# A change to a kernel

A Trainium2 kernel in raw Bass. Each change is traced through the code before it is run; then its result is given, and at the end why.

## The inputs

From the reference program:

~~~python
D_MODEL = 1024
BATCH = 1
SEQ = 512
DEPTH = 1
N_META = 16
M_HEADS = 4
M_HEAD_DIM = D_MODEL // 8
M_WIDTH = M_HEADS * M_HEAD_DIM
M_CHUNK = 64
CONV_WIDTH = 4
A_HEADS = 8
A_HEAD_DIM = D_MODEL // 16
A_WIDTH = A_HEADS * A_HEAD_DIM
KV_RANK = D_MODEL // 8
IDX_HEADS = 4
IDX_DIM = 64
IDX_SCALE = (IDX_HEADS * IDX_DIM) ** -0.5
TOPK_MAX = 256
Q_BLOCK = 128
REL_BUCKETS = 32
REL_MAX_EXACT = 16
REL_MAX_DIST = 128
N_EXPERTS = 16
N_GROUPS = 4
TOPK_EXPERTS = 2
D_EXPERT = D_MODEL // 2
DN_ALPHA = (2 * DEPTH) ** 0.25
DN_BETA = (8 * DEPTH) ** -0.25
IN_SPLITS = (M_WIDTH, M_WIDTH, M_WIDTH, M_WIDTH, M_HEADS, M_HEADS,
             A_WIDTH, KV_RANK, IDX_HEADS * IDX_DIM, IDX_DIM, IDX_HEADS,
             D_MODEL, D_MODEL)
N_IN = sum(IN_SPLITS)
kernel_name = 'hybrid_mlstm_dsa_moe_deepnorm'
_drawn_inputs = setup_inputs
def setup_inputs(seed: int = 0) -> dict:
    key = jax.random.key(seed)
    ks = jax.random.split(key, 26)
    nrm = lambda k, shape, s: jax.random.normal(k, shape, jnp.float32) * s
    gain = lambda k, shape: 1.0 + nrm(k, shape, 0.02)
    L, D, E = DEPTH, D_MODEL, N_EXPERTS
    b_if = jnp.concatenate([nrm(ks[5], (L, M_HEADS), 0.1),
                            jnp.linspace(3.0, 6.0, M_HEADS)[None] + nrm(ks[6], (L, M_HEADS), 0.1)], axis=-1)
    return {
        'x': nrm(ks[0], (BATCH, SEQ, D), 1.0),
        'meta_tokens': nrm(ks[1], (N_META, D), 1.0),
        'ln_in_g': gain(ks[2], (D,)),
        'ln_in_b': nrm(ks[3], (D,), 0.02),
        'w_in': nrm(ks[4], (L, D, N_IN), D ** -0.5),
        'conv_w': nrm(ks[7], (L, CONV_WIDTH, 2 * M_WIDTH), CONV_WIDTH ** -0.5),
        'b_if': b_if,
        'mnorm_g': gain(ks[8], (L, M_WIDTH)),
        'kv_norm_g': gain(ks[9], (L, KV_RANK)),
        'w_uk': nrm(ks[10], (L, A_HEADS, KV_RANK, A_HEAD_DIM), KV_RANK ** -0.5),
        'w_uv': nrm(ks[11], (L, A_HEADS, KV_RANK, A_HEAD_DIM), KV_RANK ** -0.5),
        'w_branch_m': nrm(ks[12], (L, M_WIDTH, D), M_WIDTH ** -0.5),
        'w_branch_a': nrm(ks[13], (L, A_WIDTH, D), A_WIDTH ** -0.5),
        'w_out': nrm(ks[14], (L, D, D), D ** -0.5 * DN_BETA),
        'ln1_g': gain(ks[15], (L, D)),
        'ln1_b': nrm(ks[16], (L, D), 0.02),
        'w_router': nrm(ks[17], (D, E), D ** -0.5),
        'b_router': nrm(ks[18], (E,), 0.01),
        'w_gate': nrm(ks[19], (L, E, D, D_EXPERT), D ** -0.5),
        'w_up': nrm(ks[20], (L, E, D, D_EXPERT), D ** -0.5),
        'w_down': nrm(ks[21], (L, E, D_EXPERT, D), D_EXPERT ** -0.5 * DN_BETA),
        'ln2_g': gain(ks[22], (L, D)),
        'ln2_b': nrm(ks[23], (L, D), 0.02),
        'rel_bias': nrm(ks[24], (REL_BUCKETS, A_HEADS), 0.2),
    }
def setup_inputs(seed=0):
    import zlib
    import numpy as np
    out = dict(_drawn_inputs(seed))
    spreads = {}
    factors = {'mnorm_g': 4.464, 'kv_norm_g': 4.53, 'ln2_g': 2.823, 'ln2_b': 2.909}
    for name, (base, spread) in spreads.items():
        noise = np.random.default_rng([zlib.crc32(name.encode()), seed]).standard_normal(out[name].shape)
        drawn = base * np.exp(spread * noise) if base else spread * noise
        out[name] = jnp.asarray(drawn.astype(out[name].dtype))
    for name, factor in factors.items():
        out[name] = (out[name] * factor).astype(out[name].dtype)
    return out
~~~

## The kernel

This version passes the check below. Parts that the changes do not touch are left out, as marked.

~~~python
import math
from contextlib import ExitStack
import numpy as np
import concourse.bass as bass
from concourse import mybir
F32 = mybir.dt.float32
F32R = mybir.dt.float32r
F16 = mybir.dt.float16
BF16 = mybir.dt.bfloat16
I32 = mybir.dt.int32
U32 = mybir.dt.uint32
ALU = mybir.AluOpType
ACT = mybir.ActivationFunctionType
AX = mybir.AxisListType
P = 128
D = 1024
KC = D // P
S = 512
TT = S // P
META = 16
T = META + S
MH = 4
# ... lines 23 to 29 left out
NE, GROUPS, EG = 16, 4, 4
GW = 32
F = 512
# ... lines 33 to 40 left out
UNIT = 2048
RAW, SPL = 3, 2
MU = 6
MR, MS = 12, 3
TILES_E = S // P
LISTS = TILES_E * NE
NO_TOKEN = 2 * S
STRIP = T
HALF = T // 2
# ... lines 50 to 63 left out
def bcast_rows(ap, n, offset=0):
    return bass.AP(tensor=ap.tensor, offset=ap.offset + offset, ap=[[0, P], [1, n]])
def build(nc, a, onehot, router_const, entries, no_token, slot_numbers, out, h_dram, table_row, negm_row, table_dram, h1_dram, list_dram, y_dram, zero_rows):
    w_in = a["w_in"][0].rearrange("(c p) n -> p c n", p=P)
    with ExitStack() as ctx:
        base = 16640
        def at(name, shape, dtype, kb):
            return nc.alloc_sbuf_tensor_at(name, shape, dtype, offset=base + int(kb * 1024))
        def sem(name):
            return ctx.enter_context(nc.semaphore(name))
# ... lines 74 to 84 left out
        ident = little("ident", [P, P])
# ... lines 86 to 104 left out
        u_tok = little("u_tok", [P, TT + 1, MH])
# ... lines 106 to 117 left out
        total2 = little("total2", [P, TT])
        negmu2 = little("negmu2", [P, TT])
        spread2 = little("spread2", [P, TT])
# ... lines 121 to 126 left out
        rstd1 = little("rstd1", [P, TT])
# ... lines 128 to 131 left out
        weight = little("weight", [P, 2, TT])
# ... lines 133 to 141 left out
        A0 = 62.0
        hT_hi = at("hT_hi", [P, KC, T], F32R, A0)
        hT_lo = at("hT_lo", [P, KC, T], F32R, A0 + 16.5)
        kT = at("kT", [P, MH, T], F32, A0 + 34)
        qT = at("qT", [P, MH, T], F32, A0 + 42.5)
        v_ext = at("v_ext", [P, TT + 1, MH, P + 1], F32, A0 + 51)
        oT = at("oT", [P, MH, S], F32, A0 + 61.5)
        khT = at("khT", [P, AH // 2, T], F32, A0 + 69.5)
        gbc = at("gbc", [P, D], F32, A0 + 69.5)
        bbc = at("bbc", [P, D], F32, A0 + 73.5)
        xm = at("xm", [META, D], F32, A0 + 77.5)
# ... lines 153 to 157 left out
        xn = at("xn", [P, TT, D], F32, A0 + 94)
# ... lines 159 to 165 stand in the diff
        score = at("score", [P, S], F32, A0 + 116.5625)
        smallT = at("smallT", [P, T], F32, A0 + 118.625)
        c_tok = at("c_tok", [P, TT + 1, R], F32, A0 + 120.75)
        cT = at("cT", [P, T], F32, A0 + 123.25)
        mask = at("mask", [P, (TT * (TT + 1) // 2) * P], BF16, A0 + 125.5)
        rows = at("rows", [P, 3, T], F32, A0 + 128)
        negm = at("negm", [P, MH, S], F32, A0 + 134.25)
# ... lines 173 to 193 left out
        h1 = at("h1", [P, TT, D], F32, A0 + 120.5)
# ... lines 195 to 209 left out
        m_hi = [at(f"m_hi{i}", [P, UNIT], F32R, x) for i, x in enumerate((A0 + 8, A0 + 16, A0 + 24))]
        m_lo = [at(f"m_lo{i}", [P, UNIT], F32R, x) for i, x in enumerate((0, 8, 16))]
# ... lines 212 to 215 left out
        hid = at("hid", [P, F], F32, 38)
        hd_hi = at("hd_hi", [P, F // P, P], F32R, 40)
        hd_lo = at("hd_lo", [P, F // P, P], F32R, 42)
        ye = [at(f"ye{i}", [P, D], F32, x) for i, x in enumerate((44, 52))]
        o_xe = at("o_xe", [P, KC, P], F32, 28)
        o_hd = at("o_hd", [P, F // P, P], F32, 40)
        y1 = at("y1", [P, TT, D], F32, A0 + 32)
# ... lines 223 to 229 stand in the diff
        e_scale = at("e_scale", [P, 1], F32, A0 + 144.5 + 1 / 16)
        yl_hi = at("yl_hi", [P, D], F32R, 52)
        yl_lo = at("yl_lo", [P, D], F32R, 32)
        g2 = at("g2", [P, D], F32, A0 + 80)
        b2 = at("b2", [P, D], F32, A0 + 84)
        low = [ctx.enter_context(nc.psum_tensor(f"low{i}", [P, 1024], F32)) for i in range(2)]
        bank = [low[0][:, 0:512], low[0][:, 512:1024], low[1][:, 0:512], low[1][:, 512:1024]]
        wide = [ctx.enter_context(nc.psum_tensor(f"wide{i}", [P, 1024], F32)) for i in range(2)]
        bank += [wide[0][:, 0:512], wide[0][:, 512:1024], wide[1][:, 0:512], wide[1][:, 512:1024]]
        names = """
# ... lines 240 to 246 left out
            wt_done widx_ready idx_done relu_ready relu_used mask_ready
            m_ready ut_done ut_ready
             silu_done conv_done kh_done kh_out vm_done vm_out
            negm_stored negm_loaded st_done md_ready d_ready w_ready
            hn_ready hnt_done hm_ready
# ... lines 252 to 264 stand in the diff
        RS_LATENT, RS_HEADS, RS_1, RS_2 = TT + 1, TT + 2, TT + 2 + MH, 2 * TT + 2 + MH
        x_loaded = [sem(f"x_loaded{i}") for i in range(TT + 1)]
# ... lines 267 to 276 left out
        U_GATE = len(units)
# ... lines 278 to 282 left out
        for half in range(2):
# ... lines 284 to 288 left out
        for half in range(2):
# ... lines 290 to 303 left out
        DOFF = [0, 512, 896, 1152, 1280]
# ... lines 305 to 317 left out
        def expert_unit(e, part):
# ... lines 319 to 322 left out
            half = a["w_down"][0][bass.ds(e, 1), :, (part % 2) * (D // 2):(part % 2 + 1) * (D // 2)]
# ... lines 324 to 330 left out
        def both_halves(t):
# ... lines 332 to 337 stand in the diff
                return bank[4 + i][:, 0:META + P * (qb + 1)]
            return wide[i % 2][:, 512 - META:512 + S]
        block = ctx.enter_context(nc.Block())
        @block.sync
        def _(sp):
            for i in range(TT):
                sp.dma_start(xn[:, i, :], a["x"][0, i * P:(i + 1) * P, :]).then_inc(x_loaded[i], 16)
            sp.dma_start(xm[:, :], a["meta_tokens"]).then_inc(x_loaded[TT], 16)
# ... lines 346 to 371 left out
            for u in range(RAW + 1, U_GATE):
# ... lines 373 to 378 left out
                elif u == 5:
                    sp.wait_ge(q["m_ready"], 1)
                    sp.dma_start(negm_row, rows[64:68, 2, META:T]).then_inc(q["negm_stored"], 16)
            load(U_GATE)
            sp.wait_ge(q["negm_stored"], 16)
            sp.wait_ge(q["kh_done"], AH // 2)
# ... lines 385 to 391 stand in the diff
                              ap=[[FX - 1, P], [1, STRIP]])
                sp.dma_start(strips[:, h, :], src).then_inc(q["strips_loaded"], 16)
            sp.dma_start(y_dram.rearrange("(a p) d -> a p d", p=P),
                         zero_rows.rearrange("(o p) d -> o p d", o=1).to_broadcast([2 * TT, P, D])).then_inc(q["load_late"], 16)
            for u in range(U_GATE + 3, NU):
                load(u)
                if u == U_BR + 2:
                    sp.wait_ge(q["heads_lo"], 2 * MH)
                    for i in range(TT):
                        sp.dma_start(h1[:, i, :], h_dram[i * P:(i + 1) * P, :]).then_inc(q["h_loaded"], 16)
            sp.dma_start(list_dram.rearrange("(p x) o -> p (x o)", p=P), no_token).then_inc(q["late_consts"], 16)
            sp.dma_start(brout[:, :], bcast_rows(a["b_router"], NE)).then_inc(q["late_consts"], 16)
            sp.dma_start(rconst[:, :], bcast_rows(router_const, 2 * NE + GROUPS)).then_inc(q["late_consts"], 16)
            sp.dma_start(count_up[:, :], bcast_rows(slot_numbers, P)).then_inc(q["late_consts"], 16)
            sp.dma_start(entry[:, :], entries).then_inc(q["late_consts"], 16)
            sp.wait_ge(q["const_done"], 5)
            sp.dma_start(wr[:, :, 0:NE], a["w_router"].rearrange("(c p) n -> p c n", p=P)).then_inc(q["late_consts"], 16)
            sp.dma_start(gb1[:, 0, :], a["ln1_g"][0].rearrange("(c p) -> p c", p=P), allow_slow_non_contiguous=True).then_inc(q["late_consts"], 16)
            sp.dma_start(gb1[:, 1, :], a["ln1_b"][0].rearrange("(c p) -> p c", p=P), allow_slow_non_contiguous=True).then_inc(q["late_consts"], 16)
            sp.dma_start(g1[:, :], bcast_rows(a["ln1_g"][0], D)).then_inc(q["late_consts"], 16)
            sp.dma_start(b1[:, :], bcast_rows(a["ln1_b"][0], D)).then_inc(q["late_consts"], 16)
            def m_load(e, part, slot):
                sp.dma_start(m_raw[slot][:, :].rearrange("p (c n) -> p c n", c=4), expert_unit(e, part)).then_inc(m_loaded[slot], 16)
# ... lines 415 to 425 left out
            with sp.Fori(1, MU * NE // MR - 1) as j:
                for slot in range(MR):
                    e, part = order[MR + slot]
# ... lines 429 to 434 left out
            sp.wait_ge(q["m_lo_ready"], MU * NE - MR + 7)
            sp.wait_ge(q["load_consts"], 16 * 3)
            sp.dma_start(g2[:, :], bcast_rows(a["ln2_g"][0], D)).then_inc(q["load_consts"], 16)
            sp.dma_start(b2[:, :], bcast_rows(a["ln2_b"][0], D)).then_inc(q["load_consts"], 16)
            def results_load():
                for i in range(TT):
                    sp.dma_start(y2[:, i, :], y_dram[S + i * P:S + (i + 1) * P, :]).then_inc(x_loaded[i], 16)
                    sp.dma_start(y1[:, i, :], y_dram[i * P:(i + 1) * P, :]).then_inc(x_loaded[i], 16)
            sp.wait_ge(q["all_scattered"], 1)
            sp.wait_ge(q["m_lo_ready"], MU * NE - MR + 4)
            results_load()
            sp.wait_ge(q["lists_ready"], 5)
# ... lines 447 to 453 stand in the diff
                    sp.wait_ge(q["o_free"], w + 1)
                    sp.sem_inc(q["passed"], 1)
                    for part in range(6):
# ... lines 457 to 466 stand in the diff
# ... lines 467 to 481 left out
            nc.gpsimd.tensor_copy(ident_b[:, :], ident[:, :]).then_inc(q["const_done"], 1)
# ... lines 483 to 499 left out
            step(nc.gpsimd.tensor_copy(fold[:, :], ident[:, 0:NE]))
            for g in range(1, P // GW):
                step(nc.gpsimd.tensor_tensor(fold[:, :], fold[:, :], ident[:, g * GW:g * GW + NE], ALU.add))
            nc.gpsimd.memset(rows[96:100, 2, :], 0.0).then_inc(q["const_done"], 1)
            pool.wait_ge(q["const_done"], 2)
# ... lines 505 to 507 left out
# ... lines 508 to 520 stand in the diff
                pool.wait_ge(q["rstd_ready"], RS_HEADS + h + 1)
            step(nc.gpsimd.memset(ones_f[:, :], 1.0))
            nc.gpsimd.memset(wr[:, :, :], 0.0).then_inc(q["const_done"], 1)
            pool.wait_ge(q["late_consts"], 16 * 10)
            pool.wait_ge(q["p_ready"], 4 * 2 * TT)
            for k in range(2):
                scaled = nc.gpsimd.tensor_tensor(wg[:, :, k * NE:(k + 1) * NE], wr[:, :, 0:NE],
                                                 gb1[:, k, :].rearrange("p (c o) -> p c o", o=1).to_broadcast([P, KC, NE]), ALU.mult)
                if k == 0:
                    step(scaled)
            scaled.then_inc(q["const_done"], 1)
# ... lines 532 to 613 left out
        def _(act):
# ... lines 615 to 738 left out
            act.wait_ge(q["const_done"], 3)
            for n in range(2):
                for t2 in range(2):
                    evac(B_V + 2 * n + t2, v_ext[:, 2 * t2:2 * t2 + 2, 2 * n:2 * n + 2, 0:P])
                split_hi(10 + n)
# ... lines 744 to 750 stand in the diff
            evac(B_O + 1, oT[:, 1, :], ACT.Sigmoid)
# ... lines 752 to 771 stand in the diff
                if h == 1:
# ... lines 773 to 777 left out
            nc.scalar.activation(c_meta[:, :].rearrange("p (i x) -> p i x", i=4), cT[:, 0:32].rearrange("p (o x) -> p o x", o=1).to_broadcast([P, 4, 32]),
                                 ACT.Copy).then_inc(q["side_out"], 1)
# ... lines 780 to 787 left out
            def exps(n):
                w = META + P * (n % TT + 1)
                for i in range(4):
                    slot = 4 * (n % 2) + i
                    act.wait_ge(q["l_ready"], 4 * n + i + 1)
                    nc.scalar.activation(prob[:, slot, 0:w], prob[:, slot, 0:w], ACT.Exp, scale=-1.0, bias=nmax[:, slot:slot + 1],
                                         accum_out=psums[:, slot:slot + 1]).then_inc(q["e_ready"], 1)
# ... lines 795 to 889 left out
            def hd_hi_out(e):
                act.wait_ge(q["hd_done"], e + 1)
                nc.scalar.activation(hd_hi[:, :, :], bank[3][:, :].rearrange("p (c x) -> p c x", c=F // P), ACT.Copy).then_inc(q["hd_hi_ready"], 1)
# ... lines 893 to 920 left out
            hd_hi_out(NE - 2)
# ... lines 922 to 924 left out
            m_split_hi(MU + 3, NE // 2 - 1)
# ... lines 926 to 932 stand in the diff
            act.wait_ge(q["sel_out"], 1)
            act.wait_ge(q["ye_free"], NE)
            for half in range(2):
                act.wait_ge(q["m_used"], MU * NE - 1 + half)
                nc.scalar.activation(yl_hi[:, half * 512:half * 512 + 512], bank[4 + half][:, :], ACT.Copy, scale=e_scale[:, 0:1]).then_inc(q["yl_hi_ready"], 1)
            act.wait_ge(q["lists_ready"], 5)
            over = act.value_load(most[0:1, 0:1], min_val=0, max_val=S)
            with act.If(over > P):
                act.wait_ge(q["ye_free"], NE + 1)
                with act.Fori(0, LISTS - NE) as w:
                    act.wait_ge(q["o_pe"], w * 4 + 1)
                    nc.scalar.activation(o_xe[:, :, :], wide[1][:, :].rearrange("p (c x) -> p c x", c=KC), ACT.Copy).then_inc(q["o_act"], 1)
# ... lines 945 to 947 left out
                    nc.scalar.activation(o_hd[:, :, :], bank[3][:, :].rearrange("p (c x) -> p c x", c=F // P), ACT.Copy).then_inc(q["o_act"], 1)
# ... lines 949 to 958 stand in the diff
            def take(b):
# ... lines 960 to 965 left out
            def product(outp, lhs, rhs, first=True, last=True):
                (lh, ll), (rh, rl) = lhs, rhs
                nc.tensor.matmul(outp, lh, rh, start=first, stop=False)
                nc.tensor.matmul(outp, lh, rl, start=False, stop=False)
                return nc.tensor.matmul(outp, ll, rh, start=False, stop=last)
            def by_channel(outp, u, m, lo, hi):
                wh, wl = has(u)
# ... lines 973 to 976 left out
            def all_tokens(pair, u, m):
                wh, wl = has(u)
                for k in range(KC):
                    for half in range(2):
                        lo = half * HALF
# ... lines 982 to 984 left out
            def by_token(outp, u, m, n, lo, hi):
                wh, wl = has(u)
# ... lines 987 to 1003 left out
            def first_unit(pair, m, k, half):
                lo = half * HALF
# ... lines 1006 to 1030 left out
            def index_scores(n):
                if n:
                    pe.wait_ge(q["relu_ready"], 4 * n)
                for i in range(IH):
                    lo = (i % 2) * 64
# ... lines 1036 to 1081 left out
            for n in range(2):
                by_token(bank[3][:, 256 * n:256 * (n + 1)], 8 + n, 0, 256, 0, P)
                for t2 in range(2):
                    o = take(B_V + 2 * n + t2)
                    for t in range(2):
                        lo = META + (2 * t2 + t) * P
                        mm = by_token(o[:, t * 256:(t + 1) * 256], 8 + n, 0, 256, lo, lo + P)
                    mm.then_inc(q["block_done"], 1)
                    if n == 0 and t2 == 1:
                        pe.wait_ge(q["block_out"], B_V)
# ... lines 1092 to 1111 stand in the diff
                    mm.then_inc(q["st_done"], 1)
                if h == 0:
# ... lines 1114 to 1125 stand in the diff
                        if i % 2:
# ... lines 1127 to 1132 left out
            by_channel(take(B_GATE)[:, :], U_GATE, 0, META, T).then_inc(q["block_done"], 1)
# ... lines 1134 to 1139 left out
            def logits(n, pl):
# ... lines 1141 to 1149 left out
                pair = 2 * g + pl
# ... lines 1151 to 1161 left out
            def fill(k, part):
# ... lines 1163 to 1168 left out
                wh, wl = has(U_GATE + 2 + k // 2)
# ... lines 1170 to 1225 left out
            for half in range(2):
                for br in range(2):
                    u = U_BR + 2 * half + br
                    wh, wl = has(u)
# ... lines 1230 to 1241 left out
            def out_part(half, kh, i):
                u = U_OUT + 2 * half + kh
                wh, wl = has(u)
# ... lines 1245 to 1273 left out
                                 start=True, stop=True).then_inc(q["h1t_used" if i < TT - 1 else "router_done"], 1)
            for kh in range(2):
                for i in range(TT):
                    out_part(0, kh, i)
            pe.wait_ge(q["const_done"], 6)
            pe.wait_ge(q["y_ready"], 8)
            nc.tensor.matmul(bank[3][:, 0:KC * GW], ones_f[:, :], wg[:, :, :].rearrange("p c x -> p (c x)"), start=True, stop=True).then_inc(q["wsum_done"], 1)
            out_part(1, 0, 0)
            out_part(1, 0, 1)
# ... lines 1283 to 1310 left out
            def m_unit(u, s, outp, part, x_hi, x_lo):
                pe.wait_ge(q["m_lo_ready"], u)
                wh = m_hi[s][:, :].rearrange("p (c n) -> p c n", c=4)
                wl = m_lo[s][:, :].rearrange("p (c n) -> p c n", c=4)
                for k in range(4):
                    kk = k + 4 * (part or 0)
                    mm = product(outp, (x_hi[:, kk, :], x_lo[:, kk, :]), (wh[:, k, :], wl[:, k, :]),
                                 k == 0 and part != 1, k == 3 and part != 0)
                mm.then_inc(q["m_used"], 1)
# ... lines 1320 to 1324 left out
            def hidden(e):
                pe.wait_ge(q["hid_ready"], e + 1)
                for c in range(F // P):
                    mm = nc.tensor.transpose(bank[3][:, c * P:(c + 1) * P], hid[:, c * P:(c + 1) * P], ident[:, :])
                mm.then_inc(q["hd_done"], 1)
# ... lines 1330 to 1382 left out
            m_unit(u, 1, bank[0][:, :], 0, xe_hi, xe_lo)
            m_unit(u + 1, 2, bank[0][:, :], 1, xe_hi, xe_lo)
            pe.wait_ge(q["hd_lo_ready"], NE - 1)
            pe.wait_ge(q["y_out"], NE - 1)
            m_unit(u + 2, 0, bank[4][:, :], None, hd_hi, hd_lo)
# ... lines 1388 to 1403 stand in the diff
            with pe.If(over > P):
                pe.wait_ge(q["yl_lo_ready"], 2)
                with pe.Fori(0, LISTS - NE) as w:
                    pe.wait_ge(q["o_gathered"], w * 16 + 16)
                    for c in range(KC):
                        mm = nc.tensor.transpose(wide[1][:, c * P:(c + 1) * P], xg[0][:, c * P:(c + 1) * P], ident[:, :])
# ... lines 1410 to 1418 left out
                    pe.wait_ge(q["o_dve"], w + 1)
                    for c in range(F // P):
                        mm = nc.tensor.transpose(bank[3][:, c * P:(c + 1) * P], hid[:, c * P:(c + 1) * P], ident[:, :])
                    mm.then_inc(q["o_pe"], 1)
                    pe.wait_ge(q["o_act"], w * 4 + 3)
                    for half in range(2):
                        for k in range(4):
# ... lines 1426 to 1438 stand in the diff
                    nc.tensor.matmul(o, last_selT[:, i, :], yl_hi[:, half * 512:half * 512 + 512], start=False, stop=False)
# ... lines 1440 to 1446 stand in the diff
            closing_sum(TT - 1)
        @block.vector
        def _(dve):
            step = Chain(dve, q["vec_step"])
            v = nc.vector
            def split_lo(u):
# ... lines 1453 to 1455 left out
                v.tensor_tensor(w_lo[:, u % SPL, :], raw[:, u % RAW, :], w_hi[:, u % SPL, :].bitcast(F32), ALU.subtract).then_inc(q["lo_ready"], 1)
# ... lines 1457 to 1583 left out
            split_lo(11)
# ... lines 1585 to 1597 stand in the diff
            def head_stats(h):
# ... lines 1599 to 1609 left out
            def head_scale(h):
                dve.wait_ge(q["rstd_ready"], RS_HEADS + h + 1)
                step(v.tensor_tensor(v4(hscl)[:, h, :], v4(hscl)[:, h, :], v4(hrec)[:, h, :], ALU.mult))
                for i in range(TT):
                    x = h * TT + i
                    v.tensor_scalar(num[:, i, h, 0:P], num[:, i, h, 0:P], hmv[:, x, 0:1], hscl[:, x:x + 1],
                                    ALU.subtract, ALU.mult).then_inc(q["hn_ready"], 1)
            dve.wait_ge(q["negm_loaded"], 16)
# ... lines 1618 to 1634 stand in the diff
                    head_scale(h - 2)
# ... lines 1636 to 1646 left out
            def biased(n):
                w = META + P * (n % TT + 1)
                for i in range(4):
# ... lines 1650 to 1653 left out
                    v.tensor_tensor_reduce(out=prob[:, slot, 0:w], in0=logits_at(n, i)[:, 0:w],
                                           in1=strips[:, h, STRIP - w:STRIP], scale=-1.0, scalar=3.0e38, op0=ALU.add, op1=ALU.min,
                                           accum_out=nmax[:, slot:slot + 1]).then_inc(q["l_ready"], 1)
# ... lines 1657 to 1661 left out
            def weights(n):
                w = META + P * (n % TT + 1)
                lo = 4 * (n % 2)
# ... lines 1665 to 1723 left out
                v.tensor_tensor(m_lo[n % MS][:, :], (m_spare if is_last(n, j) else m_raw[n % MR])[:, :], m_hi[n % MS][:, :].bitcast(F32), ALU.subtract).then_inc(q["m_lo_ready"], 1)
# ... lines 1725 to 1791 left out
                v.tensor_tensor(hid[:, :], bank[1][:, :], gate[:, :], ALU.mult).then_inc(q["hid_ready"], 1)
            def hd_lo_out(e):
                dve.wait_ge(q["hd_hi_ready"], e + 1)
                v.tensor_tensor(hd_lo[:, :, :], bank[3][:, :].rearrange("p (c x) -> p c x", c=F // P), hd_hi[:, :, :].bitcast(F32), ALU.subtract).then_inc(q["hd_lo_ready"], 1)
# ... lines 1796 to 1805 left out
            def lists_out(e0, e1):
                n = e1 - e0
                dve.wait_ge(q["router_done"], 2 + e1)
                pair = bank[2][:, 2 * e0:2 * e1].rearrange("p (e x) -> p e x", x=2)
# ... lines 1810 to 1881 left out
            hd_lo_out(NE - 2)
            for i in range(3):
                m_split_lo(MU + i, j)
            dve.wait_ge(q["m_lo_ready"], MU * NE - 4)
            v.tensor_tensor(last_sel[:, :, :], count_up[:, :].rearrange("p (o x) -> p o x", o=1).to_broadcast([P, TT, P]),
                            e_rank[:, :].rearrange("p (i o) -> p i o", o=1).to_broadcast([P, TT, P]), ALU.is_equal).then_inc(q["sel_ready"], 1)
# ... lines 1888 to 1907 stand in the diff
            with dve.If(over > P):
                dve.wait_ge(q["lists_loaded"], 16)
                v.tensor_scalar(source_row[:, :], result_row[:, :], S - 1, None, ALU.bitwise_and).then_inc(q["lists_ready"], 1)
                with dve.Fori(0, LISTS - NE) as w:
                    dve.wait_ge(q["o_act"], w * 4 + 2)
                    v.tensor_tensor(hid[:, :], bank[1][:, :], gate[:, :], ALU.mult).then_inc(q["o_dve"], 1)
# ... lines 1914 to 1939 stand in the diff
    from concourse.bass_utils import run_bass_kernel_spmd as run
# ... lines 1941 to 1946 left out
    def const(name, value):
        arrays[name] = value
        return nc.dram_tensor(name, value.shape, mybir.dt.from_np(value.dtype), kind="ExternalInput").ap()
# ... lines 1950 to 1955 left out
    negm_row = nc.dram_tensor("negm_row", (MH, S), F32, kind="Internal").ap()
# ... lines 1957 to 1969 left out
~~~

## The check

Each version is built for the chip and then run in the instruction-level simulator with its race detector on. The run must end, and the outputs must be finite and agree with the reference within bounds. A version can fail by a data race, a semaphore race, a deadlock, NaN or inf, wrong values, a read of memory that it has not written, or a refusal by the build. The simulator fills memory that was never written with NaN and refuses most reads of bytes that still belong to an earlier tile.

## Change 1, to the kernel above

~~~diff
--- before.py
+++ after.py
@@ -159,7 +159,9 @@
         relu = at("relu", [P, IH, S], F32, A0 + 94)
         pre = at("pre", [P, 2, CONV - 1 + T], F32, A0 + 102)
         cacc = at("cacc", [P, 2, T], F32, A0 + 106.25)
-        dw = at("dw", [P, 2, (TT * (TT + 1) // 2) * P + S], F32, A0 + 94)
+        dw = at("dw", [P, 2, (TT * (TT + 1) // 2) * P], F32, A0 + 94)
+        dw_meta = at("dw_meta", [P, S], F32, A0 + 104)
+        negm_meta = at("negm_meta", [P, S], F32, A0 + 106)
         md = at("md", [P, S], F32, A0 + 108)
         qidxT = at("qidxT", [P, IH // 2, S], F32, A0 + 110.5)
         kidx2 = at("kidx2", [P, T], F32, A0 + 114.5)
@@ -223,7 +225,6 @@
         y2 = at("y2", [P, TT, D], F32, A0 + 48)
         last_sel = at("last_sel", [P, TT, P], F32, A0 + 88)
         last_selT = at("last_selT", [P, TT, P], F32R, A0 + 90)
-        second_w = at("second_w", [P, TT, P], F32, A0 + 92)
         ones_f = at("ones_f", [P, P], F32, A0 + 144.5)
         e_rank = at("e_rank", [P, TT], F32, A0 + 144.5)
         e_weight = at("e_weight", [P, TT], F32, A0 + 144.5 + 1 / 32)
@@ -252,13 +253,13 @@
             logits_done l_ready e_ready p_ready  pm_ready ptm_done ptm_ready pv_done ha_ready fill_done fill_out gates_ready
             heads_hi heads_lo
             bm_done ba_done bm_ready y_ready y_hi y_lo
-            z_part h_loaded  vm_ready
+            z_part h_loaded vm_ready meta_loaded
             late_consts z_added h1t_done h1t_used h1t_out h1_ready h1_stored
             wsum_done wsum_ready router_done scores_ready chosen_ready  dest_ready  listed lists_loaded lists_ready
             m_hi_ready m_lo_ready m_used xe_done xe_half_hi xe_half_lo xe_hi_ready xe_lo_ready gate_ready hid_ready hd_done
             hd_hi_ready hd_lo_ready y_out passed pool_move all_scattered
             sel_ready sel_done sel_out yl_hi_ready yl_lo_ready part_ready sum_done
-            combined var2_ready out_ready out_stored
+            var2_ready out_ready out_stored
             o_loaded o_gathered o_pe o_act o_dve o_scattered o_free ye_free
         """.split()
         q = {n: sem(n) for n in names}
@@ -332,6 +333,8 @@
             return t.rearrange("p (x y) -> p x y", x=2)[:, :, 0:HALF]
         def in_halves(t):
             return t.rearrange("p (x y) -> p x y", x=2)
+        def total_of(i):
+            return (wide[1], low[0], low[1], wide[0])[i]
         def logits_at(n, i):
             qb = n % TT
             if qb < TT - 1:
@@ -385,7 +388,7 @@
             sp.dma_start(negm[:, :, :].rearrange("p h s -> p (h s)"), bass.AP(tensor=negm_row.tensor, offset=negm_row.offset, ap=[[0, P], [1, MH * S]])).then_inc(q["negm_loaded"], 16)
             for u in range(U_GATE + 1, U_GATE + 3):
                 load(u)
-            sp.wait_ge(q["st_done"], MH)
+            sp.wait_ge(q["st_done"], MH + 1)
             sp.wait_ge(q["table_stored"], 16)
             for h in range(AH):
                 src = bass.AP(tensor=table_dram.tensor, offset=table_dram.offset + h * P * FX + P - 1,
@@ -447,7 +450,7 @@
             over = sp.value_load(most[0:1, 0:1], min_val=0, max_val=S)
             with sp.If(over > P):
                 sp.wait_ge(q["m_lo_ready"], 6 * NE)
-                sp.wait_ge(q["part_ready"], 2)
+                sp.wait_ge(q["part_ready"], 4)
                 for i in range(2, TT):
                     sp.wait_ge(x_loaded[i], 48)
                 with sp.Fori(0, LISTS - NE) as w:
@@ -457,10 +460,13 @@
                         sp.dma_start(m_raw[part][:, :].rearrange("p (c n) -> p c n", c=4), expert_unit(w & (NE - 1), part)).then_inc(q["o_loaded"], 16)
                 sp.wait_ge(q["all_scattered"], 2)
                 results_load()
-            for i in range(TT):
+            for i in range(TT - 1):
                 sp.wait_ge(q["out_ready"], i + 1)
                 sp.dma_start(out[0, i * P:(i + 1) * P, :], h1[:, i, :]).then_inc(q["out_stored"], 16)
-            sp.wait_ge(q["out_stored"], 16 * TT)
+            for half in range(2):
+                sp.wait_ge(q["out_ready"], TT + half)
+                sp.dma_start(out[0, (TT - 1) * P:TT * P, half * 512:half * 512 + 512], h1[:, TT - 1, half * 512:half * 512 + 512]).then_inc(q["out_stored"], 16)
+            sp.wait_ge(q["out_stored"], 16 * (TT + 1))
         @block.gpsimd
         def _(pool):
             step = Chain(pool, q["pool_step"])
@@ -508,13 +514,12 @@
             pool.wait_ge(q["h_stored"], 16 * TT)
             step(nc.gpsimd.memset(pre[:, :, 0:CONV - 1], 0.0))
             step(nc.gpsimd.memset(v_ext[:, TT, :, :], 0.0))
-            nc.gpsimd.memset(v_ext[:, :, :, P:P + 1], 1.0).then_inc(q["const_done"], 1)
+            step(nc.gpsimd.memset(u_tok[:, 0, 1:2], -1e30))
+            for h in range(MH):
+                step(nc.gpsimd.memset(u_tok[32 * h:32 * h + META, 0, 1:2], 3e38))
+                step(nc.gpsimd.memset(v_ext[32 * h:32 * h + META, TT, h, P:P + 1], 1.0))
+            nc.gpsimd.memset(v_ext[:, 0:TT, :, P:P + 1], 1.0).then_inc(q["const_done"], 1)
             pool.wait_ge(q["const_done"], 3)
-            pool.wait_ge(q["relu_used"], TT - 1)
-            step(nc.gpsimd.memset(dw[:, 0, DOFF[TT]:], 0.0))
-            pool.wait_ge(q["silu_done"], 2 * MH)
-            nc.gpsimd.memset(dw[:, 1, DOFF[TT]:], 0.0).then_inc(q["const_done"], 1)
-            pool.wait_ge(q["const_done"], 4)
             for h in range(MH):
                 pool.wait_ge(q["var_ready"], RS_HEADS + h + 1)
                 nc.gpsimd.tensor_tensor(hscl[:, TT * h:TT * (h + 1)], hvar[:, TT * h:TT * (h + 1)], mhalf[:, 0:TT], ALU.pow).then_inc(q["rstd_ready"], 1)
@@ -744,7 +749,13 @@
                 silu(6 + n)
                 if n == 0:
                     index_relu(2)
-            nc.scalar.activation(v_ext[0:META, TT, :, 0:P], bank[3][0:META, :].rearrange("p (x y) -> p x y", x=MH), ACT.Copy).then_inc(q["vm_ready"], 1)
+            nc.scalar.activation(dw_meta[0:META, :], bank[3][0:META, :], ACT.Copy).then_inc(q["vm_ready"], 1)
+            act.wait_ge(q["vm_ready"], 1)
+            for h in range(MH):
+                act.dma_start(v_ext[32 * h:32 * h + META, TT, h, 0:P], dw_meta[0:META, h * P:(h + 1) * P]).then_inc(q["meta_loaded"], 16)
+            act.wait_ge(q["silu_done"], 2 * MH)
+            act.wait_ge(q["negm_stored"], 16)
+            act.dma_start(negm_meta[:, :], bass.AP(tensor=negm_row.tensor, offset=negm_row.offset, ap=[[S, MH], [0, 32], [1, S]])).then_inc(q["meta_loaded"], 16)
             act.wait_ge(q["m_ready"], 1)
             nc.scalar.activation(rows[64:68, 0, :], rows[64:68, 0, :], ACT.Exp, scale=-1.0).then_inc(q["side_out"], 1)
             evac(B_O, oT[:, 0, :], ACT.Sigmoid)
@@ -752,20 +763,22 @@
             split_hi(U_GATE)
             evac(B_O + 2, oT[:, 2, :], ACT.Sigmoid)
             act.wait_ge(q["ut_ready"], 1)
+            act.wait_ge(q["meta_loaded"], 80)
+            nc.scalar.activation(dw_meta[:, :], negm_meta[:, :], ACT.Exp, bias=u_tok[:, 0, 0:1]).then_inc(q["d_ready"], 1)
             act.wait_ge(q["negm_loaded"], 16)
-            act.wait_ge(q["const_done"], 4)
             for h in range(MH + 1):
                 if h < MH:
                     act.wait_ge(q["md_ready"], h + 1)
                     if h >= 2:
                         act.wait_ge(q["block_done"], B_NUM + 2 * (h - 1))
-                    for j in range(TT):
+                    for j in reversed(range(TT)):
                         u = u_tok[:, 1 + j, h:h + 1]
                         step(nc.scalar.activation(dw[:, h % 2, DOFF[j]:DOFF[j] + P], md[:, j * P:(j + 1) * P], ACT.Exp, bias=u))
                         if j < TT - 1:
-                            step(nc.scalar.activation(dw[:, h % 2, DOFF[j] + P:DOFF[j + 1]], negm[:, h, (j + 1) * P:S], ACT.Exp, bias=u))
-                    nc.scalar.activation(dw[0:META, h % 2, DOFF[TT]:DOFF[TT] + S], negm[0:META, h, :], ACT.Exp,
-                                         bias=u_tok[0:META, 0, h:h + 1]).then_inc(q["d_ready"], 1)
+                            wide_decay = nc.scalar.activation(dw[:, h % 2, DOFF[j] + P:DOFF[j + 1]], negm[:, h, (j + 1) * P:S], ACT.Exp, bias=u)
+                            if j:
+                                step(wide_decay)
+                    wide_decay.then_inc(q["d_ready"], 1)
                 if h == 0:
                     evac(B_O + 3, oT[:, 3, :])
                     split_hi(U_GATE + 1)
@@ -926,7 +939,9 @@
             result_out(0, MU * NE - 4, NE - 1)
             m_split_hi(MU + 4, NE // 2 - 1)
             m_split_hi(MU + 5, NE // 2 - 1)
-            hd_hi_out(NE - 1)
+            for half in range(2):
+                act.wait_ge(q["hd_done"], NE + half)
+                nc.scalar.activation(hd_hi[:, 2 * half:2 * half + 2, :], bank[3 - half][:, 0:2 * P].rearrange("p (c x) -> p c x", c=2), ACT.Copy).then_inc(q["hd_hi_ready"], 1)
             act.wait_ge(q["sel_done"], 1)
             nc.scalar.activation(e_scale[:, :], bank[7][:, 0:1], ACT.Copy)
             nc.scalar.activation(last_selT[:, :, :], bank[6][:, :].rearrange("p (i x) -> p i x", i=TT), ACT.Copy).then_inc(q["sel_out"], 1)
@@ -949,10 +964,10 @@
                     act.wait_ge(q["o_pe"], w * 4 + 4)
                     nc.scalar.activation(ye[0][:, :], wide[0][:, :], ACT.Copy).then_inc(q["o_act"], 1)
             for i in range(TT):
-                act.wait_ge(q["combined"], i + 1)
-                step(nc.scalar.activation(y1[:, i, :], h1[:, i, :], ACT.Copy, accum_out=total2[:, i:i + 1]))
+                act.wait_ge(q["sum_done"], i + 1)
+                step(nc.scalar.activation(y1[:, i, :], total_of(i)[:, :], ACT.Copy, accum_out=total2[:, i:i + 1]))
                 step(nc.scalar.activation(negmu2[:, i:i + 1], total2[:, i:i + 1], ACT.Copy, scale=-1.0 / D))
-                step(nc.scalar.activation(y1[:, i, :], h1[:, i, :], ACT.Square, bias=negmu2[:, i:i + 1], accum_out=spread2[:, i:i + 1]))
+                step(nc.scalar.activation(y1[:, i, :], total_of(i)[:, :], ACT.Square, bias=negmu2[:, i:i + 1], accum_out=spread2[:, i:i + 1]))
                 nc.scalar.activation(var2[:, i:i + 1], spread2[:, i:i + 1], ACT.Copy, scale=1.0 / D, bias=LN_EPS / ALPHA ** 2).then_inc(q["var2_ready"], 1)
         @block.tensor
         def _(pe):
@@ -1092,20 +1107,23 @@
                         index_scores(2)
             channel_unit(10, B_O)
             pe.wait_ge(q["side_out"], 4)
-            for i in range(TT + 1):
-                n, lo = (P, META + (i - 1) * P) if i else (META, 0)
-                nc.tensor.transpose(bank[2][0:n, 320 + 4 * i:324 + 4 * i], rows[64:68, 1, lo:lo + n], ident[64:68, 64:68])
+            for h in range(MH):
+                nc.tensor.matmul(bank[2][32 * h:32 * h + 32, 320:321], rows[64:68, 1, 0:32], ident[64:68, 64 + h:65 + h], start=True, stop=True)
+            for i in range(TT):
+                nc.tensor.transpose(bank[2][:, 324 + 4 * i:328 + 4 * i], rows[64:68, 1, META + i * P:META + (i + 1) * P], ident[64:68, 64:68])
             for i in range(TT):
                 mm = nc.tensor.transpose(bank[2][:, 340 + 4 * i:344 + 4 * i], rows[64:68, 0, META + i * P:META + (i + 1) * P], ident[64:68, 64:68])
             mm.then_inc(q["ut_done"], 1)
             channel_unit(11, B_O + 2)
             pe.wait_ge(q["vm_ready"], 1)
             pe.wait_ge(q["silu_done"], 2 * MH)
+            for h in range(MH):
+                mm = nc.tensor.matmul(bank[4][32 * h:32 * h + 32, :], kT[:, h, 0:32], qT[:, h, META:T], start=True, stop=True)
+            mm.then_inc(q["st_done"], 1)
             for h in range(MH + 1):
                 if h < MH:
                     if h:
-                        pe.wait_ge(q["w_ready"], h)
-                    nc.tensor.matmul(bank[4][0:META, :], kT[:, h, 0:META], qT[:, h, META:T], start=True, stop=True)
+                        pe.wait_ge(q["w_ready"], h + 1)
                     for j in range(TT):
                         o = bank[5][:, :] if j == 0 else bank[6][:, 0:384] if j == 1 else bank[7][:, 0:256] if j == 2 else bank[7][:, 256:384]
                         mm = nc.tensor.matmul(o, kT[:, h, META + j * P:META + (j + 1) * P], qT[:, h, META + j * P:T], start=True, stop=True)
@@ -1114,12 +1132,12 @@
                     by_channel(take(B_EARLY)[:, :], U_GATE, P, META, T).then_inc(q["block_done"], 1)
                 if h:
                     g = h - 1
-                    pe.wait_ge(q["w_ready"], h)
+                    pe.wait_ge(q["w_ready"], h + 1)
                     for i in range(TT):
                         if i % 2 == 0:
                             o = take(B_NUM + 2 * g + i // 2)
                         oo = o[:, (i % 2) * (P + 1):(i % 2 + 1) * (P + 1)]
-                        nc.tensor.matmul(oo, dw[:, g % 2, DOFF[TT] + i * P:DOFF[TT] + (i + 1) * P], v_ext[:, TT, g, :], start=True, stop=False)
+                        nc.tensor.matmul(oo, dw_meta[:, i * P:(i + 1) * P], v_ext[:, TT, g, :], start=True, stop=False)
                         for j in range(i + 1):
                             lo = DOFF[j] + (i - j) * P
                             mm = nc.tensor.matmul(oo, dw[:, g % 2, lo:lo + P], v_ext[:, j, g, :], start=False, stop=(j == i))
@@ -1388,16 +1406,24 @@
             m_unit(u + 3, 1, bank[5][:, :], None, hd_hi, hd_lo)
             m_unit(u + 4, 2, bank[1][:, :], 0, xe_hi, xe_lo)
             m_unit(u + 5, 0, bank[1][:, :], 1, xe_hi, xe_lo)
+            pe.wait_ge(q["hid_ready"], NE)
+            for half in range(2):
+                for c in range(2):
+                    mm = nc.tensor.transpose(bank[3 - half][:, c * P:(c + 1) * P], hid[:, (2 * half + c) * P:(2 * half + c + 1) * P], ident[:, :])
+                mm.then_inc(q["hd_done"], 1)
             pe.wait_ge(q["sel_ready"], 1)
             for i in range(TT):
                 nc.tensor.transpose(bank[6][:, i * P:(i + 1) * P], last_sel[:, i, :], ident[:, :])
             for i in range(TT):
                 mm = nc.tensor.matmul(bank[7][:, 0:1], last_sel[:, i, :], e_weight[:, i:i + 1], start=(i == 0), stop=(i == TT - 1))
             mm.then_inc(q["sel_done"], 1)
-            hidden(NE - 1)
-            pe.wait_ge(q["hd_lo_ready"], NE)
             pe.wait_ge(q["y_out"], NE)
-            m_unit(u + 6, 1, bank[4][:, :], None, hd_hi, hd_lo)
+            pe.wait_ge(q["m_lo_ready"], u + 6)
+            wh, wl = (t[1][:, :].rearrange("p (c n) -> p c n", c=4) for t in (m_hi, m_lo))
+            for k in range(4):
+                pe.wait_ge(q["hd_lo_ready"], NE + k // 2)
+                mm = product(bank[4][:, :], (hd_hi[:, k, :], hd_lo[:, k, :]), (wh[:, k, :], wl[:, k, :]), k == 0, k == 3)
+            mm.then_inc(q["m_used"], 1)
             m_unit(u + 7, 2, bank[5][:, :], None, hd_hi, hd_lo)
             pe.wait_ge(q["lists_ready"], 5)
             over = pe.value_load(most[0:1, 0:1], min_val=0, max_val=S)
@@ -1426,13 +1452,12 @@
                             mm = nc.tensor.matmul(bank[4 + half][:, :], o_hd[:, k, :], m_raw[4 + half][:, k * 512:(k + 1) * 512], start=(k == 0), stop=(k == 3))
                     mm.then_inc(q["o_pe"], 1)
                 pe.wait_ge(q["o_act"], 4 * (LISTS - NE))
-                for i in range(TT):
-                    pe.wait_ge(x_loaded[i], 80)
+                pe.wait_ge(q["o_dve"], LISTS - NE + 4)
             def closing_sum(i):
-                pair = (wide[1], low[0], low[1], wide[0])[i]
-                pe.wait_ge(x_loaded[i], 48)
+                pair = total_of(i)
+                pe.wait_ge(q["part_ready"], 2 * i + 2)
                 for half in range(2):
-                    nc.tensor.matmul(pair[:, half * 512:half * 512 + 512], second_w[:, i, :], y2[:, i, half * 512:half * 512 + 512], start=True, stop=False)
+                    nc.tensor.matmul(pair[:, half * 512:half * 512 + 512], ident[:, :], y1[:, i, half * 512:half * 512 + 512], start=True, stop=False)
                 for half in range(2):
                     pe.wait_ge(q["yl_lo_ready"], half + 1)
                     o = pair[:, half * 512:half * 512 + 512]
@@ -1440,7 +1465,6 @@
                     mm = nc.tensor.matmul(o, last_selT[:, i, :], yl_lo[:, half * 512:half * 512 + 512], start=False, stop=True)
                 mm.then_inc(q["sum_done"], 1)
             pe.wait_ge(q["sel_out"], 1)
-            pe.wait_ge(q["sel_ready"], 2)
             for i in range(TT - 1):
                 closing_sum(i)
             pe.wait_ge(q["yl_lo_ready"], 2)
@@ -1585,13 +1609,14 @@
             topk(2, R16 // 2, R16)
             mask_out(2)
             dve.wait_ge(q["ut_done"], 1)
-            step(v.tensor_copy(u_tok[0:META, 0, :], bank[2][0:META, 320:324]))
+            dve.wait_ge(q["const_done"], 3)
+            step(v.tensor_tensor(u_tok[:, 0, 0:1], bank[2][:, 320:321], u_tok[:, 0, 1:2], ALU.min))
             step(v.tensor_copy(u_tok[:, 1:, :], bank[2][:, 324:340].rearrange("p (i x) -> p i x", i=TT)))
             v.tensor_copy(em_tok[:, :, :], bank[2][:, 340:356].rearrange("p (i x) -> p i x", i=TT)).then_inc(q["ut_ready"], 1)
             v4 = lambda t: t[:, :].rearrange("p (h i) -> p h i", h=MH)
             def masked_decay(h):
                 if h:
-                    dve.wait_ge(q["d_ready"], h)
+                    dve.wait_ge(q["d_ready"], h + 1)
                 tri = tri_st[:, :].rearrange("p (o x) -> p o x", o=1).to_broadcast([P, TT, P])
                 v.tensor_tensor(md[:, :].rearrange("p (i x) -> p i x", i=TT), negm[:, h, :].rearrange("p (i x) -> p i x", i=TT),
                                 tri, ALU.add).then_inc(q["md_ready"], 1)
@@ -1618,17 +1643,19 @@
             dve.wait_ge(q["silu_done"], 2 * MH)
             masked_decay(0)
             split_lo(12)
+            dve.wait_ge(q["d_ready"], 1)
+            dve.wait_ge(q["st_done"], 1)
+            v.scalar_tensor_tensor(out=dw_meta[:, :], in0=bank[4][:, :], scalar=float(P ** -0.5), in1=dw_meta[:, :], op0=ALU.mult, op1=ALU.mult).then_inc(q["w_ready"], 1)
             for h in range(MH):
-                dve.wait_ge(q["d_ready"], h + 1)
+                dve.wait_ge(q["d_ready"], h + 2)
                 if h + 1 < MH:
                     masked_decay(h + 1)
-                dve.wait_ge(q["st_done"], h + 1)
+                dve.wait_ge(q["st_done"], h + 2)
                 scale = float(P ** -0.5)
                 w = dw[:, h % 2, :]
                 for o, lo, hi in ((bank[5][:, :], 0, 512), (bank[6][:, 0:384], 512, 896), (bank[7][:, 0:384], 896, 1280)):
-                    v.scalar_tensor_tensor(out=w[:, lo:hi], in0=o, scalar=scale, in1=w[:, lo:hi], op0=ALU.mult, op1=ALU.mult)
-                wm = w[0:META, DOFF[TT]:DOFF[TT] + S]
-                v.scalar_tensor_tensor(out=wm, in0=bank[4][0:META, :], scalar=scale, in1=wm, op0=ALU.mult, op1=ALU.mult).then_inc(q["w_ready"], 1)
+                    wd = v.scalar_tensor_tensor(out=w[:, lo:hi], in0=o, scalar=scale, in1=w[:, lo:hi], op0=ALU.mult, op1=ALU.mult)
+                wd.then_inc(q["w_ready"], 1)
                 if h == 0:
                     split_lo(13)
                 if h >= 2:
@@ -1888,20 +1915,23 @@
             for i in range(3, 5):
                 m_split_lo(MU + i, j)
             hidden_out(NE - 1, MU * NE - 2)
-            v.tensor_tensor(second_w[:, :, :], ident[:, :].rearrange("p (o x) -> p o x", o=1).to_broadcast([P, TT, P]),
-                            weight[:, 1, :].rearrange("p (i o) -> p i o", o=1).to_broadcast([P, TT, P]), ALU.mult).then_inc(q["sel_ready"], 2)
-            hd_lo_out(NE - 1)
+            for half in range(2):
+                dve.wait_ge(q["hd_hi_ready"], NE + half)
+                v.tensor_tensor(hd_lo[:, 2 * half:2 * half + 2, :], bank[3 - half][:, 0:2 * P].rearrange("p (c x) -> p c x", c=2),
+                                hd_hi[:, 2 * half:2 * half + 2, :].bitcast(F32), ALU.subtract).then_inc(q["hd_lo_ready"], 1)
             m_split_lo(MU + 5, j)
-            def part(i):
+            def part(i, done, count):
                 dve.wait_ge(x_loaded[i], 48)
-                return v.scalar_tensor_tensor(out=y1[:, i, :], in0=y1[:, i, :], scalar=weight[:, 0, i:i + 1], in1=h1[:, i, :], op0=ALU.mult, op1=ALU.add)
+                v.scalar_tensor_tensor(out=y1[:, i, :], in0=y1[:, i, :], scalar=weight[:, 0, i:i + 1], in1=h1[:, i, :], op0=ALU.mult, op1=ALU.add).then_inc(done, 1)
+                dve.wait_ge(done, count + 1)
+                v.scalar_tensor_tensor(out=y1[:, i, :], in0=y2[:, i, :], scalar=weight[:, 1, i:i + 1], in1=y1[:, i, :], op0=ALU.mult, op1=ALU.add).then_inc(done, 1)
             def last_lo(half):
                 at_half = slice(half * 512, half * 512 + 512)
                 dve.wait_ge(q["yl_hi_ready"], half + 1)
                 v.scalar_tensor_tensor(out=yl_lo[:, at_half], in0=bank[4 + half][:, :], scalar=e_scale[:, 0:1], in1=yl_hi[:, at_half].bitcast(F32),
                                        op0=ALU.mult, op1=ALU.subtract).then_inc(q["yl_lo_ready"], 1)
-            part(0).then_inc(q["part_ready"], 1)
-            part(1).then_inc(q["part_ready"], 1)
+            part(0, q["part_ready"], 0)
+            part(1, q["part_ready"], 2)
             last_lo(0)
             last_lo(1)
             over = dve.value_load(most[0:1, 0:1], min_val=0, max_val=S)
@@ -1914,26 +1944,19 @@
                 for i in range(TT):
                     dve.wait_ge(x_loaded[i], 80)
                 for i in range(2):
-                    part(i).then_inc(q["o_dve"], 1)
-                dve.wait_ge(q["o_dve"], LISTS - NE + 2)
-            def combine(i):
-                dve.wait_ge(q["sum_done"], i + 1)
-                dve.wait_ge(q["part_ready"], i + 1)
-                v.tensor_tensor(h1[:, i, :], (wide[1], low[0], low[1], wide[0])[i][:, :], y1[:, i, :], ALU.add).then_inc(q["combined"], 1)
+                    part(i, q["o_dve"], LISTS - NE + 2 * i)
+                dve.wait_ge(q["o_dve"], LISTS - NE + 4)
             def gain(i):
                 dve.wait_ge(q["var2_ready"], i + 1)
-                step(v.scalar_tensor_tensor(out=h1[:, i, :], in0=h1[:, i, :], scalar=negmu2[:, i:i + 1], in1=g2[:, :], op0=ALU.add, op1=ALU.mult))
+                step(v.scalar_tensor_tensor(out=h1[:, i, :], in0=total_of(i)[:, :], scalar=negmu2[:, i:i + 1], in1=g2[:, :], op0=ALU.add, op1=ALU.mult))
                 dve.wait_ge(q["rstd_ready"], RS_2 + i + 1)
-                v.scalar_tensor_tensor(out=h1[:, i, :], in0=h1[:, i, :], scalar=rstd1[:, i:i + 1], in1=b2[:, :], op0=ALU.mult, op1=ALU.add).then_inc(q["out_ready"], 1)
+                for at_part in ((slice(0, D),) if i < TT - 1 else (slice(0, 512), slice(512, D))):
+                    v.scalar_tensor_tensor(out=h1[:, i, at_part], in0=h1[:, i, at_part], scalar=rstd1[:, i:i + 1], in1=b2[:, at_part],
+                                           op0=ALU.mult, op1=ALU.add).then_inc(q["out_ready"], 1)
+            part(2, q["part_ready"], 4)
+            part(3, q["part_ready"], 6)
             dve.wait_ge(q["load_consts"], 16 * 5)
-            combine(0)
-            part(2).then_inc(q["part_ready"], 1)
-            combine(1)
-            part(3).then_inc(q["part_ready"], 1)
-            gain(0)
-            combine(2)
-            combine(3)
-            for i in range(1, TT):
+            for i in range(TT):
                 gain(i)
 def kernel(**inputs):
     import concourse.bacc as bacc
~~~

### Trace

1. The hunks, in the diff's order.
 - `dw` shrinks to [P,2,1280]. `dw_meta` is placed at A0+104 and `negm_meta` at A0+106.
 - `second_w` goes.
 - The semaphore `meta_loaded` is added and `combined` removed. `total_of(i)` names PSUM pairs.
 - SP: `st_done` is now awaited at MH+1 and `part_ready` at 4. The last output tile is stored in halves.
 - Pool: `u_tok` column 1 and v_ext ones are set for four 32-partition groups. The two `dw` memsets go, with the waits on `relu_used` and `silu_done`, one `const_done` increment and the wait for 4.
 - ACT: the meta values go by DMA, one packed exp is made, and the decay loop is reversed. `hd_hi` is written in halves, and the closing statistics read PSUM.
 - PE: packed meta scores go to bank 4, the u column goes to bank 2, the last hidden transposes go to banks 3 and 2, and the closing sum adds `y1` through `ident`.
 - DVE: packed meta weights, shifted `d_ready` and `w_ready` counts, a two-step `part`, and `gain` reading PSUM.

2. Space. `dw` is 2·1280·4 = 10240 B, so A0+94 to A0+104. `dw_meta` is 2048 B, to A0+106, and `negm_meta` ends at A0+108, where `md` starts. `pre` is 2·531·4 = 4248 B from A0+102, ending near A0+106.15. `cacc` starts at A0+106.25. So `dw_meta` lies on `pre` only, and `negm_meta` lies on `pre` and `cacc`.

3. Can the ACT copy into `dw_meta` land while a convolution still reads `pre`? It is issued after `silu(6 + n)` for n = 1, the eighth silu (2*MH = 8). That silu consumes the last convolution. Its body is left out, but it needs the eighth `conv_done`. The `negm_meta` DMA comes after `act.wait_ge(q["silu_done"], 2 * MH)` and the `negm_stored` wait, so `cacc` is free too.

4. Is `relu` still read when ACT writes `dw`, now that the `relu_used` wait is gone? The first `dw` write waits for `md_ready` 1. `masked_decay(0)` sits on VectorE behind `topk(2)` and `mask_out(2)`, which need the scores made from the last relu. That data dependence covers it, as far as the printed lines show.

5. Meta path values. The u matmuls have K = 4 (rows 64:68) and M = 32, and `ident[64:68, 64+h]` picks head h, so partitions 32h..32h+31 of column 320 are all written. DVE takes the min with column 1: 3e38 on the 16 meta partitions of each group, -1e30 on the rest. The exp gives 0 on the rest. The min waits for `const_done` 3, after the steps that write column 1. `u_tok[:, 1:, :]` leaves row 0 alone.

6. `meta_loaded`: four value DMAs and one `negm_meta` DMA give 80, which ACT awaits before overwriting `dw_meta`. The DMA destinations in `v_ext` were zeroed by Pool before `const_done` 3, which ACT has awaited. The row for head g is nonzero only in partitions 32g..32g+15, so the matmul with the shared `dw_meta` picks out one head.

7. Counts in the head loop. `st_done` is 1 for the meta product and h+2 for head h. `d_ready` is 1 for meta and h+2 for head h. `w_ready` is 1 for meta and h+2 for head h. PE at h = 1 waits for `w_ready` 2, which is head 0 done. At h = 4 it waits for 5, the total. `masked_decay(1)` waits for `d_ready` 2. `wide_decay` last belongs to j = 0, issued after the others were stepped. These agree.

8. What goes with Pool's removed block? The old `const_done` chain in the printed lines:
 - `ident_b` copy → 1
 - memset of `rows[96:100, 2, :]` → 2, then a wait for 2
 - `v_ext` ones → 3, then a wait for 3
 - `dw[:, 1, DOFF[TT]:]` memset → 4, then a wait for 4
 - `wr` memset → 5
 - `scaled.then_inc` → 6

 The consumers match. `sp.wait_ge(q["const_done"], 5)` stands before the DMA into `wr`, and `pe.wait_ge(q["const_done"], 6)` stands before `wg` is read.

9. New chain: `ident_b` 1, `rows` 2, `v_ext` 3 (the added memsets use `step`, so `pool_step`), `wr` memset 4, `scaled` 5. The diff adds no `const_done` increment and leaves SP's 5 and PE's 6 as they were.

10. Run it. SP issues list_dram, brout, rconst, count_up and entry: `late_consts` = 80. It then waits for `const_done` 5. Pool has done the `wr` memset, count 4, and stands at `pool.wait_ge(q["late_consts"], 16 * 10)`. The other five DMAs (wr, two gb1, g1, b1) come after SP's wait. Pool needs 160 and has 80, while SP needs 5 and has 4. Only `scaled` could give the fifth, and it is behind Pool's wait. That is a cycle. PE's wait for 6 could not be met either.

11. Could a left-out line supply the missing one? Were there one extra increment, the old threshold 5 would not prove the `wr` memset done, nor 6 the `wg` product, and the passing code would have raced. The old counts fit the six printed increments exactly. ACT's wait for `const_done` 4 was removed, so nothing hides there.

12. The remaining places, briefly. `hd_done` and `hd_hi_ready` rise to NE+1 with matching waits. `part` waits for its own first increment: part 0 at 1, part 1 at 3, part 2 at 5, part 3 at 7, and `closing_sum(i)` waits for 2i+2. ACT overwrites `y1` only after `sum_done`. `gain` reads PSUM after `var2_ready`, so ACT's reads of that pair are over. `out_ready` reaches 5, as SP expects. One doubt is the `negm_meta` DMA, whose source is [4,32,512] against a [128,512] destination: counts agree, and whether the builder accepts the shapes is not shown.

13. Weighing. The cycle of step 10 is met on every schedule, midway through the kernel, before the router. No race was found ahead of it. A build refusal over the DMA shapes is a small possibility. The forecast is a hang: SP and Pool wait on each other through `const_done` and `late_consts`.

Verdict before the run: it deadlocks (chance of passing: 3 in 100).

### Result

The version deadlocked.

~~~text
DeadlockException: Deadlock detected!
simulate(): machine quiescent with 5 timeline(s) still parked — deadlock:
  Core 0: SP waits for PL, PL waits for SP.
  The program has branches, so an instruction said to be still to come may never run.
  Core 0: SP is stuck at I-365 (DMACopy, kernel.py:411): const_done (Sem100) is 4 and must be >= 5. PL I-707 (TensorTensor, kernel.py:532) would add 1, but comes 2 instructions after I-704, where PL is stuck.
  Core 0: PL is stuck at I-704 (EventSemaphore, just before kernel.py:532): late_consts (Sem181) is 80 and must be >= 160. SP I-365 (DMACopy, kernel.py:411) would add 16, but SP is stuck at it; 4 more instructions would add to it.
  Core 0: DVE is stuck at I-6150 (EventSemaphore, just before kernel.py:1757): late_consts (Sem181) is 80 and must be >= 160. SP I-365 (DMACopy, kernel.py:411) would add 16, but SP is stuck at it; 4 more instructions would add to it.
  Core 0: ACT is stuck at I-1544 (DMACopy, kernel.py:869): h1_ready (Sem186) is 0 and must be >= 1. DVE I-6190 (TensorScalarPtr, kernel.py:1778) would add 1, but comes 23 instructions after I-6150, where DVE is stuck; 3 more instructions would add to it.
  Core 0: PE is stuck at I-4288 (EventSemaphore, just before kernel.py:1298): const_done (Sem100) is 4 and must be >= 6. PL I-707 (TensorTensor, kernel.py:532) would add 1, but comes 2 instructions after I-704, where PL is stuck.
~~~

## Trying a fix

Steps 8 to 10 found it: const_done is 4 where SP needs 5 and PE 6, while PL holds at late_consts 80 of 160. A repair must supply the deleted increment before the wr memset; a double one at v_ext also keeps every later threshold, left-out ones included.

~~~diff
--- before.py
+++ after.py
@@ -519,5 +519,5 @@
                 step(nc.gpsimd.memset(u_tok[32 * h:32 * h + META, 0, 1:2], 3e38))
                 step(nc.gpsimd.memset(v_ext[32 * h:32 * h + META, TT, h, P:P + 1], 1.0))
-            nc.gpsimd.memset(v_ext[:, 0:TT, :, P:P + 1], 1.0).then_inc(q["const_done"], 1)
+            nc.gpsimd.memset(v_ext[:, 0:TT, :, P:P + 1], 1.0).then_inc(q["const_done"], 2)
             pool.wait_ge(q["const_done"], 3)
             for h in range(MH):
~~~

const_done now runs 1, 2, 4, 5, 6. Waits for 3 pass only after the v_ext ones, SP's 5 still means the wr memset and PE's 6 the wg product, so the cycle opens. No address changes. The remaining risk is in the closing code that never ran: the split hidden transposes, the two-step part and the PSUM statistics. Their printed counts agree, so a pass is likely. Chance of passing: 84 in 100.

The patched version passed the check.

The run confirms that the cycle is gone and that the closing code, now reached, ends with right values; it was not run on a chip. The patch cures the fault and gives up nothing of the change. "A repair must supply the deleted increment" is too strong: SP's wait could go to 4 and PE's to 5 instead, with any wait for more than 3 in the left-out lines lowered by one too. As patched, `const_done` no longer takes the value 3. The change's hunks were not tested one by one. Nothing printed shows whether the run took the `over > P` branches, so the pass does not show that the changed waits inside them are right.

## Why change 1 failed

The rule that decides the case is that a wait for an absolute count is met only by increments that can be issued without passing that wait. It comes from the code and the message.

Before the change, Pool's second `dw` memset gave one of the increments that SP's threshold counted, so SP could issue the last five `late_consts` loads, which Pool's wait for 160 needs.

A chip would hang too: the Trainium skill's page on debugging hangs names unsatisfiable semaphore waits as a cause.

The trace in hindsight. Steps 8 to 10 decided it, and they hold. Step 2 is wrong where it says that `dw_meta` lies on `pre` only and `negm_meta` on `pre` and `cacc`: `xn` holds 4·1024·4 = 16384 B from A0+94 to A0+110 and so lies under both as well. The slip did not affect the forecast, since `pre` and `cacc` already reuse those bytes of `xn` in the passing kernel. Step 11 soundly rules out an unseen increment, and the message bears it out. Steps 3 and 4 leaned on left-out bodies (`silu`, `topk`, `mask_out`). The patched version passes with those lines untouched, so in the simulator their orders hold. Step 12's doubt about the `[4, 32, 512]` source of the `negm_meta` DMA is settled as well: the builder accepts it, and the patched version gives right values.

To carry over. When a removed block carried an increment on a counter that later code awaits by absolute value, recount every remaining increment and every later threshold on all engines, not only the wait next to the removed work.
